# A change to a kernel

A Trainium2 kernel in raw Bass. Each change is traced through the code before it is run; then its result is given, and at the end why.

## The inputs

From the reference program:

~~~python
D_MODEL = 1024
BATCH = 1
SEQ = 256
DEPTH = 1
MIX_WIDTH = D_MODEL
MLA_WIDTH = MIX_WIDTH // 2
RET_WIDTH = MIX_WIDTH - MLA_WIDTH
MLA_HEADS = 4
MLA_NOPE_DIM = 128
MLA_ROPE_DIM = 64
MLA_QK_DIM = MLA_NOPE_DIM + MLA_ROPE_DIM
MLA_V_DIM = MLA_WIDTH // MLA_HEADS
MLA_Q_RANK = 256
MLA_KV_RANK = 128
Q_BLOCK = 128
RET_HEADS = 4
RET_HEAD_DIM = RET_WIDTH // RET_HEADS
RET_CHUNK = 128
MEM_TOKENS = 256
CROSS_HEADS = 4
CROSS_HEAD_DIM = D_MODEL // CROSS_HEADS
N_GROUPS = 4
EXPERTS_PER_GROUP = 8
N_EXPERTS = N_GROUPS * EXPERTS_PER_GROUP
TOP_K = 2
EXPERT_FF = 256
ROPE_BASE = 10000.0
EPS = 1e-6
NEG_INF = -1e30
IN_SPLITS = (MLA_Q_RANK, MLA_KV_RANK, MLA_ROPE_DIM, RET_WIDTH, RET_WIDTH, RET_WIDTH, RET_WIDTH)
IN_COLS = sum(IN_SPLITS)
DEPTH_2 = 2
HEAD_DIM = 64
FOX_HEADS = 8
FOX_WIDTH = FOX_HEADS * HEAD_DIM
POOL_GROUPS = 4
POOL_WINDOWS = (2, 4, 8, 16)
POOL_WIDTH = D_MODEL - FOX_WIDTH
POOL_GROUP_DIM = POOL_WIDTH // POOL_GROUPS
RWKV_HEADS = D_MODEL // HEAD_DIM
def setup_inputs(seed=0):
    out = dict(first_inputs(seed))
    for name, value in second_inputs(seed + 1).items():
        if name != "x":
            out[name + "_2"] = value
    return out
def setup_inputs(seed=0):
    import zlib
    import numpy as np
    out = dict(_drawn_inputs(seed))
    spreads = {}
    factors = {'mla_q_norm_g': 7.082,
     'mla_kv_norm_g': 8.0,
     'mla_q_qk_g': 8.0,
     'mla_k_qk_g': 8.0,
     'ret_gn_g': 13.815,
     'cross_norm_g': 8.0,
     'mem_norm_g': 4.01,
     'cross_q_qk_g': 4.271,
     'cross_k_qk_g': 4.673,
     'hy_f_bias_2': 21.808,
     'hy_q_gain_2': 118.944,
     'hy_k_gain_2': 123.4,
     'rw_k_k_2': 200.0,
     'rw_ln_b_2': 200.0,
     'moe_norm_g': 8.0,
     'router_b_group': 8.0,
     'router_b_expert': 8.0,
     'ffn_norm_2': 3.246,
     'hy_pool_scale_2': 33.063,
     'rw_w0_2': 3.654,
     'rw_w1_2': 8.0,
     'rw_w2_2': 8.0,
     'rw_a0_2': 2.776,
     'rw_a1_2': 3.354,
     'rw_a2_2': 3.321,
     'rw_k_a_2': 20.662,
     'rw_r_k_2': 2.979,
     'rw_ln_w_2': 44.842}
    for name, (base, spread) in spreads.items():
        noise = np.random.default_rng([zlib.crc32(name.encode()), seed]).standard_normal(out[name].shape)
        drawn = base * np.exp(spread * noise) if base else spread * noise
        out[name] = __import__('jax').numpy.asarray(drawn.astype(out[name].dtype))
    for name, factor in factors.items():
        out[name] = (out[name] * factor).astype(out[name].dtype)
    return out
~~~

## The kernel

This version passes the check below. Parts that the changes do not touch are left out, as marked.

~~~python
import itertools
from contextlib import ExitStack
import numpy as np
import concourse.bass as bass
from concourse import mybir
F32 = mybir.dt.float32
R32 = mybir.dt.float32r
I32 = mybir.dt.int32
ALU = mybir.AluOpType
ACT = mybir.ActivationFunctionType
AX = mybir.AxisListType
P = 128
S = 256
T = S // P
D = 1024
KD = D // P
# ... lines 17 to 20 left out
QK = ND + RD
IN1 = QR + KVR + RD + 4 * RW
G, EPG, FF = 4, 8, 256
FH, HD, FW = 8, 64, 512
# ... lines 25 to 27 left out
RH = D // HD
GN_EPS = 64e-5
CH = 64
GL, DL = 160, 64
CONST = {}
def _constants():
    i = np.arange(P)
    parts = {}
    parts["ident"] = np.eye(P)
    causal = np.where(i[None, :] <= i[:, None], 0.0, NEG)
    parts["cmask"] = np.concatenate([causal, np.zeros((P, P)), causal], 1)
    half = 64
    parts["invf"] = np.repeat((10000.0 ** (-np.arange(half, dtype=np.float64) / half))[None], P, 0)
    lg = np.log(1.0 - 2.0 ** (-5.0 - np.arange(H)))
    dec = np.zeros((P, H, 3, P))
    for h in range(H):
        d = i[None, :] - i[:, None]
        diag = np.where(d >= 0, np.exp(np.maximum(d, 0) * lg[h]), 0.0)
        dec[:, h, 0] = diag
        dec[:, h, 1] = np.exp((d + P) * lg[h])
        dec[:, h, 2] = diag
    parts["decay"] = (dec * P ** -0.5).reshape(P, -1)
    pool = np.zeros((P, 4, 3, P))
    j = np.arange(S)
    for g, w in enumerate(POOLS):
        m = np.where((j[:, None] <= j[None, :]) & (j[:, None] > j[None, :] - w), 1.0, 0.0)
        m = m / np.minimum(j + 1, w)[None, :] - np.eye(S)
# ... lines 55 to 57 left out
    parts["pool"] = pool.reshape(P, -1)
    sel = np.zeros((P, FH, P))
    for h in range(FH):
        sel[h, h] = 1.0
    parts["sel"] = sel.reshape(P, -1)
    parts["tri"] = (i[:, None] <= i[None, :]).astype(float)
    parts["ones"] = np.ones((P, P))
    blk = i // CH
    same = blk[:, None] == blk[None, :]
    strict = same & (i[:, None] < i[None, :])
    incl = same & (i[:, None] <= i[None, :])
# ... lines 69 to 75 stand in the diff
    parts["rwcum"] = c * (incl - half_to_mid)
    parts["rwcumx"] = c * (strict - half_to_mid)
    parts["rwends"] = np.concatenate([(c * (incl - half_to_mid))[:, CH - 1::CH], (c * half_to_mid)[:, CH - 1::CH]], 1)
    parts["eye2"] = np.concatenate([np.eye(CH)] * 2, 0)
    lv = []
    b = 1
    ic = np.arange(CH)
    while b < CH:
# ... lines 84 to 86 left out
    eye = np.eye(CH)
    parts["rwlev"] = np.concatenate([np.concatenate([eye - m for m in lv[1:]], 1)] * 2, 0)
    parts["rwlevT"] = np.concatenate([eye - lv[0].T] * 2, 0)
    parts["strictP"] = (i[:, None] < i[None, :]).astype(float)
    parts["iota"] = np.repeat(np.arange(P)[None], P, 0)
    parts["gidx"] = np.repeat(np.arange(8)[None], P, 0)
    out, at = [], 0
    for k, v in parts.items():
        CONST[k] = (at, at + v.shape[1])
        at += v.shape[1]
        out.append(v.astype(np.float32))
    return np.ascontiguousarray(np.concatenate(out, 1))
# ... lines 99 to 108 left out
def build(nc, out, phases="ABCDEFGO", **A):
    ctx = ExitStack()
    with ctx:
# ... lines 112 to 124 left out
        def sem(name):
            if name not in sems:
                sems[name] = ctx.enter_context(nc.semaphore(name))
            return sems[name]
# ... lines 129 to 137 left out
        full = {r: sem(f"full_{r}") for r in RINGS}
        moved = {r: sem(f"moved_{r}") for r in RINGS}
# ... lines 140 to 144 left out
        def fill(pe, ring, name):
            n, size = filled[ring], len(RINGS[ring])
            filled[ring] += 1
            jobs[name] = (ring, n)
            if n >= size:
                pe.wait_ge(moved[ring], moves(ring, n - size + 1))
            return RINGS[ring][n % size]
        def take(eng, ring, name):
            n = taken[ring]
            assert jobs[name] == (ring, n), (name, jobs[name], ring, n)
            taken[ring] += 1
            eng.wait_ge(full[ring], n + 1)
            return RINGS[ring][n % len(RINGS[ring])]
        def peek(eng, name):
            ring, n = jobs[name]
            eng.wait_ge(full[ring], n + 1)
            return RINGS[ring][n % len(RINGS[ring])]
        def await_moved(eng, *names):
            need = {}
            for name in names:
                ring, n = jobs[name]
                need[ring] = max(need.get(ring, 0), n + 1)
            for ring, n in need.items():
                eng.wait_ge(moved[ring], moves(ring, n))
# ... lines 169 to 172 left out
        SLOT, SLOTS, MORE = 2048, 8, 9
        WORK = 26496
        arena = sb_both("arena", SLOTS * SLOT + WORK)
        ring_w, work = arena[:, 0:SLOTS * SLOT], arena[:, SLOTS * SLOT:]
        rounded_at["ring_w"], rounded_at["work"] = rounded_at["arena"], rounded_at["arena"] + 4 * SLOTS * SLOT
# ... lines 178 to 185 left out
        def slot_view(slots, parts, kt, cols, as_rounded=False):
            if slots[0] < SLOTS:
                name, base, at = "ring_w", ring_w, slots[0] * SLOT
            elif slots[0] < 13:
                name, base, at = "work", work, EXTRA + (slots[0] - SLOTS) * SLOT
            elif slots[0] < 15:
                name, base, at = "work", work, 6144 + (slots[0] - 13) * SLOT
# ... lines 193 to 196 left out
            return base[0:parts, at:at + kt * cols].rearrange("p (k n) -> p k n", k=kt)
# ... lines 198 to 206 left out
        def unit(name, src, kt, cols, parts=P, slot=None, pieces=None):
            s = next_slot[0] if slot is None else slot
            next_slot[0] = (s + 1) % SLOTS
            views[name] = (s,), parts, kt, cols
# ... lines 211 to 222 left out
        def stream(sp, names):
            for name in names:
# ... lines 225 to 232 left out
                if name.startswith("w_ro."):
                    await_moved(sp, "Z1.0.1")
# ... lines 235 to 334 left out
        def norm_act(act, u, src, xn=xn, sq=sq, dst_stat=0, ready=None, by_row=False):
            for t in range(T):
# ... lines 337 to 341 left out
                to, x_ = xn[:, t], src[:, t]
                if by_row:
                    to, x_ = to.rearrange("q (k p) -> q p k", k=KD), x_.rearrange("q (p k) -> q p k", k=KD)
# ... lines 345 to 354 left out
        def norm_pe(pe, u, xn=xn, tiles=range(T), ring="D"):
# ... lines 356 to 367 left out
        def norm_half_dve(dve, u, gain, t, half, hT=hT, gi=0, gains=None):
# ... lines 369 to 378 left out
        def norm_linear(pe, u, name, n_cols, rings, first=True, between=None):
# ... lines 380 to 400 left out
        def part_high_act(act, name, n):
# ... lines 402 to 406 left out
            nc.scalar.copy(part_high(name, n), unit_view(f"{name}.{c}.{k0}")).then_inc(sem("w_high"), 1)
# ... lines 408 to 415 left out
        def norm_split_dve(dve, u, gain, t, gi=0, halves=range(2)):
            tok = slice(t * P, (t + 1) * P)
# ... lines 418 to 424 left out
        def rounded_linear(pe, u, name, rings, order, ahead_of={}):
            rest = range(2, parts_of(name)[-1][0] + 1)
            for c, t in order + [(c, t) for c in rest for t in range(T)]:
# ... lines 428 to 431 left out
                tok = slice(t * P, (t + 1) * P)
# ... lines 433 to 453 left out
        def row_dma(eng, name, r):
            src = A[name]
            axes = "abc"[:len(src.shape)]
            flat = src.rearrange(" ".join(axes) + " -> (" + " ".join(axes) + ")") if len(axes) > 1 else src
            eng.dma_start(rows_in[COL[name]:COL[name] + r, :], flat.rearrange("(r c) -> r c", c=P)).then_inc(sem("rows_in"), 16)
# ... lines 459 to 490 left out
            nc.tensor.transpose(ps[:, 0:NROWS], rows_in[0:NROWS, :], ident[0:NROWS, 0:NROWS]).then_inc(full["D"], 1)
        def start_dve(dve):
            ps = take(dve, "D", "cols")
            nc.vector.tensor_copy(cols[:, 0:NROWS], ps[:, 0:NROWS]).then_inc(moved["D"], 1)
# ... lines 495 to 521 left out
        def rope(eng, ve, link, x, n, half, t, scratch, step, done=None):
# ... lines 523 to 684 left out
        def mixA_act(act):
# ... lines 686 to 716 left out
            for c, w_ in ((0, 512), (1, 256)):
                ps = take(act, "A", f"uq.{c}.0")
                nc.scalar.copy(qk[:, 0, 0].rearrange("p h d -> p (h d)")[:, c * 512:c * 512 + w_], ps[:, 0:w_]).then_inc(moved["A"], 1)
            for c in range(2):
# ... lines 721 to 723 left out
                nc.scalar.copy(val[:, 0, 2 * c:2 * c + 2], v[:, :, ND:]).then_inc(moved["A"], 1)
# ... lines 725 to 731 left out
            for j in range(2):
                for kind, dst, n in (("nopeT", nopeT, P), ("ropeT", ropeT, RD)):
                    ps = take(act, "A", f"{kind}.{j}.0")
                    nc.scalar.copy(dst[0:n, j, 0:2], ps[0:n, :].rearrange("p (a b) -> p a b", a=2)).then_inc(moved["A"], 1)
# ... lines 736 to 767 left out
        def mixA_dve(dve):
# ... lines 769 to 798 left out
                nc.vector.tensor_copy(qk[:, 1, 0].rearrange("p h d -> p (h d)")[:, c * 512:c * 512 + w_], ps[:, 0:w_]).then_inc(moved["D"], 1)
# ... lines 800 to 803 left out
                nc.vector.tensor_copy(val[:, 1, 2 * c:2 * c + 2], v[:, :, ND:]).then_inc(moved["D"], 1)
# ... lines 805 to 807 left out
            for t in range(T):
                q_ = qk[:, t].rearrange("p j h d -> p (j h) d")
                s_ = scr[:, 0:8 * QK].rearrange("p (a b) -> p a b", a=8)
# ... lines 811 to 836 left out
                    nc.vector.tensor_copy(dst[0:n, j, 2:4], ps[0:n, :].rearrange("p (a b) -> p a b", a=2)).then_inc(moved["D"], 1)
# ... lines 838 to 858 left out
                nc.vector.tensor_copy(ro[:, t].rearrange("p h d -> p (h d)"), ps[:, :]).then_inc(moved["D"], 1)
# ... lines 860 to 1064 left out
        def stepT_act(act, u, i, down_done, o="", per=1):
# ... lines 1066 to 1068 left out
            nc.scalar.copy(actT[:, i % 2].rearrange("p a b -> p (a b)"), ps[:, 0:FF]).then_inc(moved["TT" + o], 1)
# ... lines 1070 to 1285 left out
        def moe_y_act(act, q):
# ... lines 1287 to 1290 left out
            for c in range(2):
                act.wait_ge(sem("down_moe"), 2 * q + c + 1)
                nc.scalar.copy(ysb[:, c * 512:(c + 1) * 512], RINGS["Y"][0][c][:, :]).then_inc(moved["Y"], 1)
# ... lines 1294 to 1322 left out
        def moe_dve(dve):
# ... lines 1324 to 1338 left out
                V.tensor_copy(logit[:, t], ps[:, 0:36]).then_inc(moved["D"], 1)
# ... lines 1340 to 1349 left out
            mine, other = bc(bias8, EPG, 3), bc(bias8, EPG, 2)
# ... lines 1351 to 1380 left out
            V.tensor_copy(place_of, by_tile).then_inc(moved["D"], 1)
            ps = take(dve, "D", "count")
            V.tensor_copy(count, ps[:, 0:NE]).then_inc(moved["D"], 1)
# ... lines 1384 to 1480 left out
        def add_swiglu(ph, u, layer, after, fenced, gu_slots=GU_SLOTS, d_slots=D_SLOTS):
# ... lines 1482 to 1497 left out
            def cut(dve, piece_no):
# ... lines 1499 to 1514 left out
                s_ = slice(piece * k, (piece + 1) * k)
                split(h[:, s_], low_slot(j)[:, s_], low_slot(j, False)[:, s_], sem(f"cut_{u}"))
            def gu3_pe(pe, i, middle):
# ... lines 1518 to 1520 left out
                tok = slice(t * P, (t + 1) * P)
# ... lines 1522 to 1601 left out
            def input_dve(dve, t):
                for half in range(2):
                    ring = "DN"[t]
                    ps = take(dve, ring, f"hT_{u}.{t}.{half}")
                    h4, tok = slice(half * 4, half * 4 + 4), slice(t * P, (t + 1) * P)
# ... lines 1607 to 1610 left out
                    split(hTh[:, h4, tok], hTl[:, h4, tok], hT[:, h4, tok], sem(f"input_cut_{u}"))
# ... lines 1612 to 1730 left out
        def fox_act(act):
# ... lines 1732 to 1757 left out
            for p in range(FH // 2):
                act.wait_ge(sem("fnmax"), p + 1)
                for h in (2 * p, 2 * p + 1):
                    for t, (lo, hi) in enumerate(((0, P), (P, 3 * P))):
# ... lines 1762 to 1784 left out
        def fox_dve(dve):
# ... lines 1786 to 1811 left out
            def turned_qk():
                dve.wait_ge(sem("zeros"), 4)
                dve.wait_ge(sem("gains_in"), 80)
                for t in range(T):
                    for j in range(2):
                        ps = take(dve, "D", f"fT.{j}.{t}")
                        v = ps[:, :].rearrange("p (k n) -> p k n", k=4)
                        s_ = slice(t * P, (t + 1) * P)
                        if j == 0:
                            V.tensor_scalar(fqz[0:HD, 0::2, s_], v[0:HD], cols[0:HD, P:P + 1], None, ALU.mult)
                            V.tensor_scalar(fqz[HD:, 1::2, s_], v[HD:], cols[HD:, P:P + 1], None, ALU.mult).then_inc(moved["D"], 1)
                        else:
                            V.tensor_scalar(fkT[:, :, s_], v, cols[:, P + 1:P + 2], None, ALU.mult).then_inc(moved["D"], 1)
# ... lines 1825 to 1840 left out
            V.tensor_scalar(ncumT[0:FH], ps[0:FH, P:3 * P], -1.0, None, ALU.mult).then_inc(moved["D"], 1)
# ... lines 1842 to 1847 left out
            def pair_scores_dve(p):
                pair = slice(2 * p, 2 * p + 2)
                for h in (2 * p, 2 * p + 1):
                    ps = take(dve, "D", f"fscore.{h}")
                    for t, (lo, hi) in enumerate(((0, P), (P, 3 * P))):
# ... lines 1853 to 1856 left out
                L(V.tensor_reduce(fst[:, 4, pair], fsc[:, pair, 0:P], AX.X, ALU.max, negate=True))
                V.tensor_reduce(fst[:, 5, pair], fsc[:, pair, P:], AX.X, ALU.max, negate=True).then_inc(sem("fnmax"), 1)
            def pair_probs_dve(p):
                pair = slice(2 * p, 2 * p + 2)
                dve.wait_ge(sem("fexp"), 4 * p + 4)
                L(V.reciprocal(fst[:, 6:8, pair], fst[:, 6:8, pair]))
                for t, (lo, hi) in enumerate(((0, P), (P, 3 * P))):
                    V.tensor_tensor(fsc[:, pair, lo:hi], fsc[:, pair, lo:hi], bc(fst[:, 6 + t, pair], hi - lo, 2),
# ... lines 1865 to 1867 left out
                V.tensor_tensor(mixT[:, p, :], ps[:, 0:S], gateT[:, p, :], ALU.mult).then_inc(moved["D"], 1)
# ... lines 1869 to 1887 left out
        k_ = view(10240, T, D)
        v_ = view(12288, T, D)
        a_ = view(14336, T, D)
        s_ = view(16384, T, D)
# ... lines 1892 to 1902 left out
        R0 = ring_w[:, 0:4 * SLOT]
        RB = ring_w[:, 4 * SLOT:8 * SLOT]
        AR = [R0[:, 0:2048].rearrange("p (q j n) -> p q j n", q=8, j=2), view(0, 8, 2, P)]
        BK = [R0[:, 2048:4096].rearrange("p (q j n) -> p q j n", q=8, j=2), view(2048, 8, 2, P)]
        NM = [R0[:, 4096:8192].rearrange("p (h n) -> p h n", h=RH), view(4096, RH, 256)]
        MV = [R0[:, 2048:3072].rearrange("p (h n) -> p h n", h=RH), view(2048, RH, HD)]
# ... lines 1909 to 1915 stand in the diff
        in_ring = lambda at: at
        in_work = lambda at: SLOTS * SLOT + at
        MV_AT = (in_ring(2048), in_work(2048))
        NM_AT = (in_ring(4096), in_work(4096))
        RT_AT = in_ring(4 * SLOT)
        YI_AT = tuple(in_ring(4 * SLOT + 1024 * (1 + t)) for t in range(T))
        def two_blocks(w, first, second):
            one = arena[w, first:first + HD]
            return bass.AP(tensor=one.tensor, offset=one.offset, ap=[one.ap[0], [second - first, 2], [1, HD]])
        HALVES = (slice(0, CH), slice(CH, P))
# ... lines 1926 to 1930 left out
        NP_ = RH // 2
        if "F" in phases:
            FWORK = work[:, 20480:23552]
            lw1, la1 = (FWORK[:, o:o + KD * DL].rearrange("p (k n) -> p k n", k=KD) for o in (0, 512))
            lw2, la2 = FWORK[:, 1024:2048], FWORK[:, 2048:3072]
            def key_units(name, w):
                for i, (c, k0) in enumerate(((0, 0), (0, 4), (1, 0), (1, 4))):
# ... lines 1938 to 1945 left out
            key_units("w_rv", dram2("rw_w_v_2"))
# ... lines 1947 to 1950 left out
            for i, (c, k0) in enumerate(((0, 0), (0, 4), (1, 0), (1, 4))):
# ... lines 1952 to 1955 left out
        KEYS = ("w_rk", "w_rr", "w_rv")
# ... lines 1957 to 1959 left out
        x_high = {"w_rk": view_r(18432, KD, S), "w_rr": rounded4("const", pool_at), "w_rv": view_r(18432, KD, S)}
        x_low = {"w_rk": view_r(6144, KD, S), "w_rr": view_r(4096, KD, S), "w_rv": view_r(6144, KD, S)}
# ... lines 1962 to 1964 left out
        def w_count(name, c, k0):
            return COUNT_FROM["w_rk"] + 4 * KEYS.index(name) + QUARTERS.index((c, k0)) + 1
        def high_act(act, name, c, k0):
            _, _, slots, value = units[unit_at[f"{name}.{c}.{k0}"]]
            act.wait_ge(arrived[slots[0]], value)
            if name == "w_rk":
                act.wait_ge(sem("down_f0"), 16 + 2 * QUARTERS.index((c, k0)))
            nc.scalar.copy(w_high(name, c, k0), unit_view(f"{name}.{c}.{k0}")).then_inc(sem("w_high"), 1)
# ... lines 1973 to 1977 left out
        def key_linear(pe, name, rings, x_ready, second=None):
            order = [(0, 0), (1, 0), (0, 1), (1, 1)] if second is not None else [(0, 0), (0, 1), (1, 0), (1, 1)]
            for c, t in order:
                if second is not None and (c, t) == (1, 0):
                    second()
                tok = slice(t * P, (t + 1) * P)
                ps = fill(pe, rings[t], f"{name}.{c}.{t}")
                for k in range(KD):
# ... lines 1986 to 1991 left out
                    mm = three_passes(ps[:, :], (x_high[name][:, k, tok], x_low[name][:, k, tok]),
# ... lines 1993 to 1997 left out
        def rwkv_pe(pe):
# ... lines 1999 to 2018 left out
            for i, (name, lowT) in enumerate((("lw", wlow), ("la", alow)), 1):
# ... lines 2020 to 2032 left out
            def cumulative(t):
                for c in range(2):
                    for which in ("rwcum", "rwcumx"):
                        ps = fill(pe, "A", f"{which}.{c}.{t}")
                        nc.tensor.matmul(ps[:, :], C(which), s_[:, t, c * 512:(c + 1) * 512],
# ... lines 2038 to 2040 left out
            for t in range(T):
                for q in range(NP_):
                    o = (q * T + t) * 4
                    sq_ = s_[:, t, q * P:(q + 1) * P]
                    mm = nc.tensor.matmul(ps[:, o:o + 4], sq_, C("rwends"), start=True, stop=True)
            mm.then_inc(full["D"], 1)
            key_linear(pe, "w_rv", "AA", lambda t, half: pe.wait_ge(sem("x_low"), COUNT_FROM["f"] + 6))
# ... lines 2048 to 2054 left out
                                 start=True, stop=False)
            for t, c, ps in gates:
                nc.tensor.matmul(ps[:, :], glow[0:GL - P, 1, t * P:(t + 1) * P],
                                 w2[0:GL - P, 1, c * 512:(c + 1) * 512], start=False, stop=True).then_inc(full["A"], 1)
            turn_pe(pe, 0)
            products_pe(pe, 0)
# ... lines 2061 to 2066 stand in the diff
            inverse_start_pe(pe, 1)
# ... lines 2068 to 2073 stand in the diff
            turn_output_pe(pe, 0)
            scan_pe(pe, 3)
            def outputs(t):
                if t:
                    turn_output_pe(pe, t)
                await_moved(pe, f"ryT.{t}.1")
# ... lines 2080 to 2084 left out
        def turn_pe(pe, t):
            pe.wait_ge(sem("hats"), t + 1)
            for g in range(4):
                for kind, (x0, x1) in (("AR", (s_, r_)), ("BK", (a_, k_))):
                    ps = fill(pe, "A", f"{kind}.{t}.{g}")
                    for q in range(2):
                        o = (2 * g + q) * P
                        for j, src in enumerate((x0, x1)):
                            mm = nc.tensor.transpose(ps[:, (2 * q + j) * P:(2 * q + j + 1) * P], src[:, t, o:o + P], ident)
                    mm.then_inc(full["A"], 1)
        def products_pe(pe, t):
            for g in range(4):
                await_moved(pe, f"BK.{t}.{g}")
                pair = [fill(pe, "D", f"NM.{t}.{g}.{par}") for par in range(2)]
                for q in range(2):
# ... lines 2100 to 2109 stand in the diff
            ps = fill(pe, ring, f"{name}.{t}.{half}")
            for h in range(8):
                for w in HALVES:
                    mm = nc.tensor.matmul(ps[w, h * HD:(h + 1) * HD], lhs(w, 8 * half + h), rhs(w, 8 * half + h),
                                          start=True, stop=True)
            mm.then_inc(full[ring], 1)
# ... lines 2116 to 2125 stand in the diff
                for r, rows in enumerate(HALVES):
                    for x, cols_ in enumerate(HALVES):
                        h = 8 * half + 2 * j + x
                        mm = nc.tensor.matmul(out(pair[r], cols_, j), lhs(rows, h), rhs(rows, h), start=True, stop=True)
                        if j == 3 and x:
                            mm.then_inc(full[ring], 1)
        def level_pe(pe, t, lv):
            E = EL[lv % 2]
            one_block = lambda ps, c, j: ps[c, j * HD:(j + 1) * HD]
            for half in range(2):
                if lv == 0:
                    await_moved(pe, f"X2.{t}.{half}")
                    blocks_pe(pe, "D", "Q0", t, half, lambda w, h: NM[t][w, h, 0:CH], lambda w, h: E[w, h])
                    blocks_pe(pe, "A", "RY0", t, half, lambda w, h: E[w, h], lambda w, h: NM[t][w, h, 0:CH])
# ... lines 2140 to 2143 left out
                if lv == LEVELS - 1:
                    blocks_pe(pe, "A", f"RY{lv}", t, half, lambda w, h: E[w, h], lambda w, h: Yi[t][w, h])
                    continue
                crossed_pe(pe, "D", f"Q{lv}.{t}", half, lambda r, h: RT[r, h], lambda r, h: E[r, h], one_block)
                if lv < LEVELS - 2:
                    crossed_pe(pe, "A", f"RY{lv}.{t}", half, lambda r, h: E[r, h],
                               lambda r, h: two_blocks(r, RT_AT + h * HD, YI_AT[t] + h * HD),
# ... lines 2151 to 2153 left out
        def chunks_pe(pe, t):
            tok = lambda x, w, h: x[w, t, h * HD:(h + 1) * HD]
            for half in range(2):
                await_moved(pe, f"RY{LEVELS - 1}.{t}.{half}", f"Mv.{t}.{half}")
                for g in (2 * half, 2 * half + 1):
                    ps = fill(pe, "A", f"UG.{t}.{g}")
                    for i in range(4):
                        h = 4 * g + i
                        for w in HALVES:
                            mm = nc.tensor.matmul(ps[w, i * P:(i + 1) * P].rearrange("p (b n) -> p b n", b=2), Yi[t][w, h],
                                                  two_blocks(w, MV_AT[t] + h * HD, in_work(16384 + t * D + h * HD)),
                                                  start=True, stop=True)
# ... lines 2166 to 2203 stand in the diff
            t, c = ch // 2, ch % 2
            await_moved(pe, f"Z1.{t}.1")
            pe.wait_ge(sem("state"), ch)
            w = HALVES[c]
            pair = [fill(pe, "D", f"yS.{ch}.{par}") for par in range(2)]
            for q in range(NP_):
                for par, p in enumerate(HALVES):
                    mm = nc.tensor.matmul(pair[par][w, q * HD:(q + 1) * HD], HT[p, q, w], SS[p, ch % 2, q],
# ... lines 2212 to 2214 left out
            if ch < 3:
                pair = [fill(pe, "D", f"S.{ch}.{par}") for par in range(2)]
                for q in range(NP_):
                    for par, p in enumerate(HALVES):
                        mm = nc.tensor.matmul(pair[par][p, q * HD:(q + 1) * HD], WZ[p, c, q, 0:HD], SS[p, ch % 2, q],
# ... lines 2220 to 2222 left out
        def rwkv_act(act):
            norm_act(act, "f", X, ready=lambda t: await_moved(act, "y_f0") if t else act.wait_ge(sem("added_f0"), 1))
            def x_high_act(name, x, count, tok=slice(0, S), half=slice(0, KD)):
                act.wait_ge(sem("xi"), count)
                nc.scalar.copy(x_high[name][:, half, tok], x[:, half, tok]).then_inc(sem("x_high"), 1)
            for t in range(T):
                for half in range(2):
                    x_high_act("w_rk", xi[0], 2 * t + half + 1, slice(t * P, (t + 1) * P), slice(4 * half, 4 * half + 4))
# ... lines 2231 to 2233 left out
            for c in range(2):
                copy_chunk_act(act, f"w_rk.{c}.0", k_[:, 0, c * 512:(c + 1) * 512])
            for name, lowT, fn in (("lw", wlow, ACT.Tanh), ("la", alow, ACT.Copy)):
# ... lines 2237 to 2240 left out
                for c in range(2):
                    for t in range(T):
                        ps = take(act, "A", f"{name}.{c}.{t}")
                        dst = s_ if name == "lw" else a_
# ... lines 2245 to 2250 left out
            x_high_act("w_rv", xi[0], 8)
            high_act(act, "w_rv", 0, 0)
            high_act(act, "w_rv", 0, 4)
            copy_chunk_act(act, "w_rr.1.0", r_[:, 0, 512:1024])
            act.wait_ge(sem("xi"), 9)
            for t in range(T):
                if t:
                    act.wait_ge(sem("hats"), t)
                for c in range(2):
                    w = slice(c * 512, (c + 1) * 512)
# ... lines 2261 to 2265 left out
                if t == 0:
                    high_act(act, "w_rv", 1, 0)
                    high_act(act, "w_rv", 1, 4)
                    for c in range(2):
                        for t_ in range(T):
                            copy_chunk_act(act, f"w_rv.{c}.{t_}", v_[:, t_, c * 512:(c + 1) * 512])
            act.wait_ge(sem("fsum"), 1)
            nc.scalar.activation(fch, fch, ACT.Exp).then_inc(sem("fch"), 1)
            ps = take(act, "A", "glow")
            nc.scalar.activation(glow[:, 0], ps[:, 0:S], ACT.Sigmoid)
            nc.scalar.activation(glow[0:GL - P, 1], ps[0:GL - P, S:], ACT.Sigmoid).then_inc(moved["A"], 1)
            for t in range(T):
                if t:
# ... lines 2279 to 2293 stand in the diff
        def turn_act(act, t):
            for g in range(4):
# ... lines 2296 to 2306 stand in the diff
                    ps = take(act, "A", f"RY{lv}.{t}.{half}")
                    to = Yi[t] if lv else RT
                    nc.scalar.copy(flat(to[:, 8 * half:8 * half + 8]), ps[:, :]).then_inc(moved["A"], 1)
                    continue
                peek(act, f"RY{lv}.{t}.{half}.1")
                for r in range(2):
                    ps = take(act, "A", f"RY{lv}.{t}.{half}.{r}")
                    if lv < LEVELS - 2:
                        nc.scalar.copy(turned_blocks(half, r, YI_AT[t]),
                                       ps[:, :].rearrange("p (b j n) -> p b j n", b=2, j=4)).then_inc(moved["A"], 1)
                    else:
                        nc.scalar.copy(Yi[t][:, 8 * half + r:8 * half + 8:2],
                                       ps[:, 0:256].rearrange("p (j n) -> p j n", j=4)).then_inc(moved["A"], 1)
# ... lines 2320 to 2326 stand in the diff
        def rwkv_pool(pool):
            norm_pool(pool, "f")
            L = links["pool"]
            pool.wait_ge(sem("rstd_f"), T)
            nc.gpsimd.memset(wlow[HD:HD + 1], 1.0).then_inc(sem("low_ones"), 1)
# ... lines 2332 to 2346 left out
        def rwkv_rows(sp):
            for i, name in enumerate(("rw_k_k_2", "rw_k_a_2", "rw_r_k_2", "rw_ln_w_2", "rw_ln_b_2")):
                src = A[name] if name != "rw_r_k_2" else A[name].rearrange("a h d -> a (h d)")
                sp.dma_start(rows5[:, i], src.to_broadcast([P, D])).then_inc(sem("rows5_in"), 16)
        def rwkv_dve(dve):
            L, V = links["dve"], nc.vector
            def shift(i, tiles=range(T), half=slice(0, KD)):
                if i >= 2:
                    peek(dve, ("w_rk.1.1", "lwlow", "lalow", "w_rr.1.1")[i - 2])
                mu = ORDER[i][1]
                tok = slice(tiles[0] * P, (tiles[-1] + 1) * P)
                for k in range(KD)[half]:
                    last = V.scalar_tensor_tensor(xi[i % 2][:, k, tok], dxT[:, k, tok], col("rw_mu_2", 1, 8 * mu + k),
                                                  hT[:, k, tok], ALU.mult, ALU.add)
                last.then_inc(sem("xi"), 1)
            def x_low_dve(name, x, count, tok=slice(0, S), half=slice(0, KD)):
                dve.wait_ge(sem("x_high"), count)
                V.tensor_tensor(x_low[name][:, half, tok], x[:, half, tok], x_high[name][:, half, tok].bitcast(F32),
                                ALU.subtract).then_inc(sem("x_low"), 1)
            halves = slice(0, 4), slice(4, 8)
            for t in range(T):
                first = max(1, t * P)
                for half in range(2):
# ... lines 2370 to 2374 left out
                    L(V.tensor_tensor(dxT[:, hk, first:(t + 1) * P], hT[:, hk, first - 1:(t + 1) * P - 1],
                                      hT[:, hk, first:(t + 1) * P], ALU.subtract))
                    shift(0, (t,), hk)
                for half in range(2):
                    x_low_dve("w_rk", xi[0], 2 * t + half + 1, slice(t * P, (t + 1) * P), halves[half])
# ... lines 2380 to 2385 left out
            for c in range(2):
                copy_chunk_dve(dve, f"w_rk.{c}.1", k_[:, 1, c * 512:(c + 1) * 512])
# ... lines 2388 to 2398 left out
            x_low_dve("w_rv", xi[0], 5)
            low_dve(dve, "w_rv", 0, 0)
            low_dve(dve, "w_rv", 0, 4)
            copy_chunk_dve(dve, "w_rr.1.1", r_[:, 1, 512:1024])
            shift(5)
            low_dve(dve, "w_rv", 1, 0)
            low_dve(dve, "w_rv", 1, 4)
            ps = take(dve, "D", "fraw")
            V.tensor_copy(fraw.rearrange("p q t c -> p (q t c)"), ps[:, 0:64]).then_inc(moved["D"], 1)
# ... lines 2408 to 2414 left out
            h16 = lambda v: v.rearrange("p (h d) -> p h d", h=RH)
            await_moved(dve, "w_rk.1.0", "w_rk.1.1", "w_rr.1.0", "w_rr.1.1", "la.1.1")
            for t in range(T):
                r, k, a, s = r_[:, t], k_[:, t], a_[:, t], s_[:, t]
# ... lines 2419 to 2432 left out
                peek(dve, "fraw")
# ... lines 2434 to 2438 left out
            peek(dve, "g.1.1")
# ... lines 2440 to 2457 left out
            moments_dve(dve, 1, range(RH))
# ... lines 2459 to 2463 left out
                V.tensor_tensor(x_, x_, ps[:, :], ALU.add).then_inc(moved["D"], 1)
# ... lines 2465 to 2471 left out
                V.tensor_tensor(x_, x_, ps[:, :], ALU.add).then_inc(moved["D"], 1)
# ... lines 2473 to 2478 left out
        def products_dve(dve, t):
            V = nc.vector
            for half in range(2):
                for g in (2 * half, 2 * half + 1):
                    for par in range(2):
                        ps = take(dve, "D", f"NM.{t}.{g}.{par}")
                        V.tensor_tensor(NM[t][:, 4 * g + par:4 * g + 4:2], ps[:, :].rearrange("p (h n) -> p h n", h=2),
                                        bc(C("rwmask"), 2, 1), ALU.mult).then_inc(moved["D"], 1)
                await_moved(dve, f"NM.{t}.{2 * half + 1}.1")
                h8 = slice(8 * half, 8 * half + 8)
                links["dve"](V.tensor_tensor(NM[t][:, h8, 0:CH], NM[t][:, h8, 0:CH], bc(C("eye2"), 8, 1), ALU.add))
                V.tensor_tensor(Yi[t][:, h8], NM[t][:, h8, 0:CH], bc(C("rwlevT"), 8, 1), ALU.mult).then_inc(sem("Y2"), 1)
        def level_dve(dve, t, lv):
            V = nc.vector
            E, mask = EL[(lv + 1) % 2], C("rwlev")[:, lv * CH:(lv + 1) * CH]
# ... lines 2494 to 2496 left out
                    V.tensor_tensor(E[:, 8 * half:8 * half + 8], eight(ps), bc(mask, 8, 1), ALU.mult).then_inc(moved["D"], 1)
# ... lines 2498 to 2502 left out
        def chunks_dve(dve, t):
            V = nc.vector
            for half in range(2):
                q4 = slice(4 * half, 4 * half + 4)
                for c, w in enumerate(HALVES):
                    ps = take(dve, "D", f"HW{c}.{t}.{half}")
# ... lines 2509 to 2514 stand in the diff
        def first_state_dve(dve):
            await_moved(dve, "Z1.0.1")
            dve.wait_ge(sem("fch"), 1)
            nc.vector.tensor_tensor(SS[:, 1], WZ[:, 0, :, HD:], bc(fch[:, 0], HD, 2), ALU.mult).then_inc(sem("state"), 1)
        def scan_dve(dve, ch):
            V = nc.vector
            t, c = ch // 2, ch % 2
            w = HALVES[c]
            await_moved(dve, f"y.{t}.1")
            for par in range(2):
                ps = take(dve, "D", f"yS.{ch}.{par}")
                y = r_[w, t].rearrange("p (q x d) -> p q x d", q=NP_, x=2)[:, :, par]
                V.tensor_tensor(y, y, ps[w, :].rearrange("p (q d) -> p q d", q=NP_), ALU.add).then_inc(moved["D"], 1)
            if ch < 3:
                for par, p in enumerate(HALVES):
                    ps = take(dve, "D", f"S.{ch}.{par}")
# ... lines 2531 to 2540 left out
        def variance_dve(dve, t):
            for h in range(RH):
# ... lines 2543 to 2545 left out
        bn_y = rst[:, 12:18].rearrange("p a b -> p (a b)").rearrange("p (h s) -> p h s", h=RH)
        mv_y = [rst[:, a:a + 2].rearrange("p a b -> p (a b)").rearrange("p (h s) -> p h s", h=RH) for a in (18, 20)]
        gated_bias = [k_[:, 0], a_[:, 0]]
        def gates_pool(pool):
            L = links["pool"]
            h16 = lambda v: v.rearrange("p (h d) -> p h d", h=RH)
            await_moved(pool, "Z1.0.1", "g.1.1")
            for t in range(T):
                b = gated_bias[t]
                L(nc.gpsimd.tensor_tensor(h16(b), h16(v_[:, t]), bc(rst[:, 4 + t], HD, 2), ALU.mult))
# ... lines 2556 to 2559 left out
        def group_norm(link, e, t, rstd_ready):
            h16 = lambda v: v.rearrange("p (h d) -> p h d", h=RH)
# ... lines 2562 to 2575 left out
        def sp_stream(sp):
# ... lines 2577 to 2586 left out
            if "F" in phases:
                at, rows = unit_at["lora"], unit_at["w_rv.0.0"]
# ... lines 2589 to 2591 left out
                peek(sp, "la.1.1")
# ... lines 2593 to 2631 left out
def kernel(**inputs):
# ... lines 2633 to 2636 left out
    for name, a in list(inputs.items()) + [("const_table", CONSTANTS)]:
        a = np.ascontiguousarray(a)
# ... lines 2639 to 2646 left out
~~~

## The check

Each version is built for the chip and then run in the instruction-level simulator with its race detector on. The run must end, and the outputs must be finite and agree with the reference within bounds. A version can fail by a data race, a semaphore race, a deadlock, NaN or inf, wrong values, a read of memory that it has not written, or a refusal by the build. The simulator fills memory that was never written with NaN and refuses most reads of bytes that still belong to an earlier tile. The race detector takes semaphore waits and drains, with what follows from them, as order. Queue order serves between TensorE's matmuls and transposes, except in the row-tile case below; on another engine it does not order a compute instruction's write after an earlier compute instruction's read, whatever the distance. It also counts as data races, when nothing orders them, two engines on one PSUM bank and 32-partition quadrant, reads included; two matmuls from different row tiles of one tiling mode into one bank and quadrant; and two Pool instructions in which different Q7 cores both read or both write the same 16 partitions, the cores being counted from each operand's start partition. A wait on an engine's compute instruction covers its earlier compute instructions. Most reads of SBUF or PSUM bytes last written under another tensor's name are refused, padding included.

## Change 1, to the kernel above

~~~diff
--- before.py
+++ after.py
@@ -69,7 +69,7 @@
     ii = i % CH
     strict_c = ii[:, None] < np.arange(CH)[None, :]
     incl_c = ii[:, None] <= np.arange(CH)[None, :]
-    parts["rwmask"] = np.concatenate([-1.0 * strict_c, incl_c, strict_c, incl_c], 1).astype(float)
+    parts["rwmask"] = np.concatenate([-1.0 * strict_c, strict_c, incl_c, incl_c], 1).astype(float)
     mid = blk * CH + CH // 2 - 1
     half_to_mid = (same & (i[:, None] <= mid[None, :])).astype(float)
     c = -np.exp(-0.5)
@@ -1909,7 +1909,10 @@
         RT = RB[:, 0:1024].rearrange("p (h n) -> p h n", h=RH)
         Yi = [RB[:, 1024 * (1 + t):1024 * (2 + t)].rearrange("p (h n) -> p h n", h=RH) for t in range(T)]
         EL = [RB[:, o:o + 1024].rearrange("p (h n) -> p h n", h=RH) for o in (3072, 4096)]
-        UG = RB[:, 4096:6144].rearrange("p (h n) -> p h n", h=RH)
+        UG = RB[:, 4096:5120].rearrange("p (h n) -> p h n", h=RH)
+        UV = [x.rearrange("p (h n) -> p h n", h=RH) for x in (RB[:, 5120:6144], work[:, 22528:23552])]
+        BKEY = [[x.rearrange("p (h n) -> p h n", h=RH) for x in (first, work[:, 3072:4096])]
+                for first in (R0[:, 3072:4096], s_[:, 0])]
         HT = RB[:, 6144:7168].rearrange("p (q n) -> p q n", q=8)
         SS = RB[:, 7168:8192].rearrange("p (b q n) -> p b q n", b=2, q=8)
         WZ = view(20480, 2, 8, P)
@@ -2061,6 +2064,8 @@
             inverse_start_pe(pe, 0)
             for lv in range(LEVELS):
                 level_pe(pe, 0, lv)
+                if lv == 0:
+                    values_pe(pe, 0)
             turn_pe(pe, 1)
             products_pe(pe, 1)
             chunks_pe(pe, 0)
@@ -2068,6 +2073,7 @@
             for lv in range(LEVELS):
                 level_pe(pe, 1, lv)
                 if lv == 0:
+                    values_pe(pe, 1)
                     scan_pe(pe, 1)
             chunks_pe(pe, 1)
             scan_pe(pe, 2)
@@ -2100,10 +2106,11 @@
                     for j in range(2):
                         for w in HALVES:
                             for par, p in enumerate(HALVES):
-                                o = 256 * q + P * j
-                                mm = nc.tensor.matmul(pair[par][w, o:o + P].rearrange("p (x n) -> p x n", x=2),
-                                                      BK[t][p, 2 * g + q, j, w], AR[t][p, 2 * g + q, :, w],
-                                                      start=True, stop=True)
+                                c = HALVES.index(w)
+                                to = HALVES[1 - c] if j else w
+                                four = pair[par][to, 256 * q:256 * q + 256].rearrange("p (x n) -> p x n", x=4)
+                                mm = nc.tensor.matmul(four[:, j:3 + c:2 + c - j], BK[t][p, 2 * g + q, j, w],
+                                                      AR[t][p, 2 * g + q, :, w], start=True, stop=True)
                                 if q and j and w is HALVES[1]:
                                     mm.then_inc(full["D"], 1)
         def blocks_pe(pe, ring, name, t, half, lhs, rhs):
@@ -2116,10 +2123,19 @@
         def inverse_start_pe(pe, t):
             for half in range(2):
                 await_moved(pe, f"NM.{t}.{2 * half + 1}.1")
-                blocks_pe(pe, "A", "Mv", t, half, lambda w, h: NM[t][w, h, 2 * CH:3 * CH],
-                          lambda w, h: v_[w, t, h * HD:(h + 1) * HD])
                 pe.wait_ge(sem("Y2"), 2 * t + half + 1)
                 blocks_pe(pe, "A", "X2", t, half, lambda w, h: Yi[t][w, h], lambda w, h: C("eye2")[w])
+        def values_pe(pe, t):
+            pe.wait_ge(sem("swapped"), (32, 192)[t])
+            for half in range(2):
+                ps = fill(pe, "A", f"Mv.{t}.{half}")
+                for i in range(8):
+                    h = 8 * half + i
+                    for c, w in enumerate(HALVES):
+                        other = HALVES[1 - c]
+                        mm = nc.tensor.matmul(ps[w, i * HD:(i + 1) * HD], NM[t][other, h, CH:2 * CH], UV[c][other, h],
+                                              start=True, stop=True)
+                mm.then_inc(full["A"], 1)
         def crossed_pe(pe, ring, name, half, lhs, rhs, out):
             pair = [fill(pe, ring, f"{name}.{half}.{r}") for r in range(2)]
             for j in range(4):
@@ -2166,38 +2182,32 @@
                     mm.then_inc(full["A"], 1)
             for half in range(2):
                 await_moved(pe, f"UG.{t}.{2 * half + 1}")
-                ps = fill(pe, "A", f"y.{t}.{half}")
-                for i in range(8):
-                    h = 8 * half + i
-                    o = slice(i * HD, (i + 1) * HD)
-                    for w in HALVES:
-                        nc.tensor.matmul(ps[w, o], NM[t][w, h, CH:2 * CH], UG[w, h, 0:HD], start=True, stop=False)
-                    for w in HALVES:
-                        mm = nc.tensor.matmul(ps[w, o], NM[t][w, h, 3 * CH:], tok(v_, w, h), start=False, stop=True)
-                mm.then_inc(full["A"], 1)
                 pair = [fill(pe, "D", f"HW{c}.{t}.{half}") for c in range(2)]
                 for q in range(4):
                     for c, w in enumerate(HALVES):
                         for par, p in enumerate(HALVES):
                             h = 8 * half + 2 * q + par
-                            mm = nc.tensor.matmul(pair[c][p, q * P:(q + 1) * P].rearrange("p (b n) -> p b n", b=2),
-                                                  UG[w, h, HD:],
-                                                  two_blocks(w, NM_AT[t] + h * 256 + CH, in_work(14336 + t * D + h * HD)),
+                            mm = nc.tensor.matmul(pair[c][p, q * P:(q + 1) * P].rearrange("p (b n) -> p b n", b=2), UG[w, h],
+                                                  two_blocks(w, NM_AT[t] + h * 256 + (2 + c) * CH, in_work(14336 + t * D + h * HD)),
                                                   start=True, stop=True)
                             if q == 3 and par:
                                 mm.then_inc(full["D"], 1)
+            pe.wait_ge(sem("swapped"), 96 * (t + 1))
+            for half in range(2):
+                ps = fill(pe, "A", f"y.{t}.{half}")
+                for i in range(8):
+                    h = 8 * half + i
+                    for c, w in enumerate(HALVES):
+                        mm = nc.tensor.matmul(ps[w, i * HD:(i + 1) * HD], NM[t][:, h, (2 + c) * CH:(3 + c) * CH], UV[c][:, h],
+                                              start=True, stop=True)
+                mm.then_inc(full["A"], 1)
                 pair = [fill(pe, "D", f"Z{c}.{t}.{half}") for c in range(2)]
                 for q in range(4):
-                    for c, w in enumerate(HALVES):
+                    for c in range(2):
                         for par, p in enumerate(HALVES):
                             h = 8 * half + 2 * q + par
-                            nc.tensor.matmul(pair[c][p, q * HD:(q + 1) * HD], tok(a_, w, h), UG[w, h, 0:HD],
-                                             start=True, stop=False)
-                    for c, w in enumerate(HALVES):
-                        for par, p in enumerate(HALVES):
-                            h = 8 * half + 2 * q + par
-                            mm = nc.tensor.matmul(pair[c][p, q * HD:(q + 1) * HD], tok(k_, w, h), tok(v_, w, h),
-                                                  start=False, stop=True)
+                            mm = nc.tensor.matmul(pair[c][p, q * HD:(q + 1) * HD], BKEY[t][c][:, h], UV[c][:, h],
+                                                  start=True, stop=True)
                             if q == 3 and par:
                                 mm.then_inc(full["D"], 1)
         def scan_pe(pe, ch):
@@ -2279,15 +2289,24 @@
                     act.wait_ge(sem("hats"), 2)
                 for c in range(2):
                     copy_chunk_act(act, f"g.{c}.{t}", g_[:, t, c * 512:(c + 1) * 512])
+            swapped_values_act(act, 0)
             turn_act(act, 0)
             inverse_start_act(act, 0)
             for lv in range(LEVELS):
                 level_act(act, 0, lv)
+                if lv == 0:
+                    values_act(act, 0)
             turn_act(act, 1)
+            swapped_keys_act(act, 0)
             chunks_act(act, 0)
+            peek(act, "Z1.0.1")
+            swapped_values_act(act, 1)
+            swapped_keys_act(act, 1)
             inverse_start_act(act, 1)
             for lv in range(LEVELS):
                 level_act(act, 1, lv)
+                if lv == 0:
+                    values_act(act, 1)
             chunks_act(act, 1)
         def flat(x):
             return x.rearrange("p h n -> p (h n)")
@@ -2296,11 +2315,23 @@
                 for kind, to in (("AR", AR), ("BK", BK)):
                     ps = take(act, "A", f"{kind}.{t}.{g}")
                     nc.scalar.copy(to[t][:, 2 * g:2 * g + 2].rearrange("p q j n -> p (q j n)"), ps[:, :]).then_inc(moved["A"], 1)
+        def swapped_values_act(act, t):
+            await_moved(act, "w_rv.1.1")
+            for c, w in enumerate(HALVES):
+                act.dma_start(flat(UV[c][HALVES[1 - c]]), v_[w, t]).then_inc(sem("swapped"), 16)
+        def swapped_keys_act(act, t):
+            peek(act, f"NM.{1}.3.1")
+            for c, w in enumerate(HALVES):
+                act.dma_start(flat(BKEY[t][c][w]), a_[w, t]).then_inc(sem("swapped"), 16)
+                act.dma_start(flat(BKEY[t][c][HALVES[1 - c]]), k_[w, t]).then_inc(sem("swapped"), 16)
+        def values_act(act, t):
+            for half in range(2):
+                ps = take(act, "A", f"Mv.{t}.{half}")
+                nc.scalar.copy(flat(MV[t][:, 8 * half:8 * half + 8]), ps[:, :]).then_inc(moved["A"], 1)
         def inverse_start_act(act, t):
             for half in range(2):
-                for name, to in (("Mv", MV[t]), ("X2", EL[0])):
-                    ps = take(act, "A", f"{name}.{t}.{half}")
-                    nc.scalar.copy(flat(to[:, 8 * half:8 * half + 8]), ps[:, :]).then_inc(moved["A"], 1)
+                ps = take(act, "A", f"X2.{t}.{half}")
+                nc.scalar.copy(flat(EL[0][:, 8 * half:8 * half + 8]), ps[:, :]).then_inc(moved["A"], 1)
         def level_act(act, t, lv):
             for half in range(2):
                 if lv in (0, LEVELS - 1):
@@ -2320,7 +2351,10 @@
         def chunks_act(act, t):
             for g in range(4):
                 ps = take(act, "A", f"UG.{t}.{g}")
-                nc.scalar.copy(flat(UG[:, 4 * g:4 * g + 4]), ps[:, :]).then_inc(moved["A"], 1)
+                u, both = slice(4 * g, 4 * g + 4), ps[:, :].rearrange("p (h b n) -> p h b n", h=4, b=2)
+                for c, w in enumerate(HALVES):
+                    nc.scalar.copy(UV[c][w, u], both[w, :, 0])
+                nc.scalar.copy(UG[:, u], both[:, :, 1]).then_inc(moved["A"], 1)
             for half in range(2):
                 ps = take(act, "A", f"y.{t}.{half}")
                 nc.scalar.copy(r_[:, t, 512 * half:512 * half + 512], ps[:, :]).then_inc(moved["A"], 1)
@@ -2509,6 +2543,8 @@
                     v = ps[:, :].rearrange("p (q n) -> p q n", q=4)
                     V.tensor_tensor(HT[:, q4, w], v[:, :, 0:HD], AR[t][:, q4, 1, w], ALU.add)
                     V.tensor_tensor(WZ[:, c, q4, 0:HD], v[:, :, HD:], bc(C("eye2"), 4, 1), ALU.add).then_inc(moved["D"], 1)
+            for half in range(2):
+                q4 = slice(4 * half, 4 * half + 4)
                 for c in range(2):
                     ps = take(dve, "D", f"Z{c}.{t}.{half}")
                     V.tensor_copy(WZ[:, c, q4, HD:], ps[:, 0:256].rearrange("p (q n) -> p q n", q=4)).then_inc(moved["D"], 1)
~~~

### Trace

1. Hunks in order.
 - `rwmask` blocks become [-strict, strict, incl, incl].
 - `UG` shrinks to RB 4096:5120. New `UV` sits at RB 5120:6144 and work 22528:23552. New `BKEY` uses R0 3072:4096, `s_[:, 0]` and work 3072:4096.
 - PE: `values_pe` is called after level 0 of each tile; `products_pe` writes its blocks through a stepped view; `Mv` leaves `inverse_start_pe`; `chunks_pe` runs HW for both halves, then waits on `swapped`, then y and Z with 128-row contraction.
 - ACT: new DMAs count on `swapped`, `values_act` is new, and UG is copied in three pieces.
 - DVE: Z is taken after both HW halves.

2. Does the stepped slice `four[:, j:3+c:2+c-j]` cover every block exactly once?
 - c=0, j=0: 0:3:2, blocks 0 and 2, rows 0-63.
 - c=0, j=1: 1:3:1, blocks 1 and 2, rows 64-127.
 - c=1, j=0: 0:4:3, blocks 0 and 3, rows 64-127.
 - c=1, j=1: 1:4:2, blocks 1 and 3, rows 0-63.
 Rows 0-63 receive {0,2,1,3} and rows 64-127 receive {1,2,0,3}. Each block is written once, so DVE reads no unwritten PSUM. Each first block is an A product and wants strict (negative for B in block 0, positive for K in block 1); each second is an R product and wants incl. The mask uses `ii = i % CH`, so crossing halves keeps it right.

3. Do row tiles collide there? `pair[par]` is fed only from rows `p` of the same `par`, so each bank sees one row tile. The increment is on q=1, j=1, w=HALVES[1], the last matmul into each bank. The Trainium skill's TensorE page says matmuls complete in program order, so that increment covers the bank.

4. `values_pe`: output `w` takes `NM[t][other, h, CH:2*CH]` against `UV[c][other, h]`. For c=0, K·A of chunk 0 lies in rows 64-127, block 1, and V of chunk 0 is sent to `UV[0][HALVES[1]]`. For c=1 both lie in rows 0-63. Row tile 1 writes only partitions 0-63 and row tile 0 only 64-127, so no bank × quadrant gets both. NM is fully moved by the two waits in `inverse_start_pe`.

5. y and Z algebra.
 - For chunk 0, NM block 2 holds B·R above K·R; `UV[0]` holds U above V. One 128-row product gives both old terms.
 - For chunk 1, block 3 has K·R above B·R and `UV[1]` has V above U.
 - `BKEY[t][c][w]` is `a_` and the other half is `k_`, aligned with U and V.
 - HW reads `(2 + c) * CH` at rows w: block 2 for rows 0-63, block 3 for rows 64-127, both B·R.
 - UG's PSUM is (h, b, n), b=0 from MV and b=1 from `s_`; the ACT copies send b=0 to UV and b=1 to UG. The shapes are 64 × 4 × 64 and 128 × 4 × 64.
 - Every group is start and stop in one matmul, so no open accumulation can lose its bits.

6. Semaphore `swapped`, with DMAs of 16 each: values 0 gives 32, keys 0 gives +64 = 96, values 1 gives 128, keys 1 gives 192. The waits are 32, 96, 192, 192. Could keys 0 satisfy the wait for 32 early? They are issued after `peek(act, "NM.1.3.1")`, and PE fills that after `values_pe(pe, 0)` has passed its wait. Could values 1 satisfy 96? They are issued after `peek(act, "Z1.0.1")`, which follows the wait for 96. 192 is the total. Every wait needs the exact total issued.

7. Are DMA sources ready and left alone? `v_` is covered by `await_moved(act, "w_rv.1.1")`. For `a_` and `k_`, ACT has already passed `act.wait_ge(sem("hats"), 2)`. The Pool overwrites `k_[:, 0]` and `a_[:, 0]` as `gated_bias` after `Z1.0.1` is moved. That count follows PE's wait for 96, so the tile 0 source reads have landed. Tile 1 DMAs read `k_[:, 1]`, `a_[:, 1]` and `v_[:, 1]`, which the printed Pool lines do not write.

8. Is the first write of UV safe?
 - `UV[1]` lies on `la2` (FWORK 2048:3072). Its matmuls precede w_rv on PE, and w_rv has completed; a gate weight left there would also be finished, because ACT has taken `g.1.1`.
 - `UV[0]` is the upper half of slot 6; w_rv is complete. It begins at 5120, where EL[1] ends, so levels do not touch it. WZ ends at 22528, exactly where `UV[1]` begins.
 The placement of `rows5` and the small statistics is left out; nothing printed puts them here.

9. Is BKEY safe?
 - R0 3072:4096 and work 3072:4096 are the upper halves of BK[0] and BK[1]. `NM.1.3.1` being full proves both products finished. MV stops at 3072 in each.
 - Tile 1 rewrites work 3072:4096 only after `Z1.0.1` is full, so Z of tile 0 has read it.
 - w_ro waits for `Z1.0.1` moved, and tile 1 uses no R0 block: `BKEY[1][0]` is `s_[:, 0]`.
 - Last PE reads of `s_[:, 0]` are UG of tile 0, before Z1.0.1. Whether omitted gate or norm lines use it as scratch is not visible.

10. Reuse of UV and UG for tile 1: V halves are overwritten after the peek of `Z1.0.1`, the last tile 0 reader. U halves are overwritten after UG.1 is full, later still. UG overlaps EL[1], last read by RY5; PE order puts that before UG is full. The two unsignalled UV copies precede the UG copy with `moved["A"]`, and a wait on that covers them. PE waits for `UG.t.3` before y.

11. Ring order and deadlock.
 - A: X2.0, X2.1, RY0.0, RY0.1, Mv.0, Mv.1 on both sides; later UG 0-3, y.0, y.1 on both.
 - D: HW0.0, HW1.0, HW0.1, HW1.1, then Z0.0, Z1.0, Z0.1, Z1.1 on both, so `take` assertions hold.
 - ACT's peek of NM.1.3.1 follows `turn_act(act, 1)`, which PE needs for those products.
 - ACT's peek of Z1.0.1 follows its own UG and y copies and the keys DMAs; PE then needs only DVE. No cycle forms.

12. Legality: both DMA sides are 64 partitions by 1024, dim 0 being the partition; `flat` joins contiguous dims. TensorE outputs stay in one bank (N at most 128). The new PSUM reads are on ACT, fp32. All new names are views of the arena, written under it before reading.

13. Nothing printed fails. The riskiest new access is the tile 1 keys DMA into `s_[:, 0]`, closed on the PE side by `peek(act, "Z1.0.1")`, with only omitted scratch uses in doubt. Next is the early V DMA into slot 6, closed by `await_moved(act, "w_rv.1.1")` after the gate copies. The forecast is a pass.

Verdict before the run: it passes the check (chance of passing: 82 in 100).

### Result

The version passed the check. It also gave the right result on a Trainium2 chip.

## Why change 1 passed

A near version failed with a data race:

~~~text
RaceCondition: Single-core race (core 0)
WRITE(arena) without proper synchronization with prior op WRITE(arena) that updates swapped to 144, but this WRITE only waited on swapped >= 96. Both are SDMA packets (numbered per (queue, engine) ring, over the whole run, in the order their producers registered them): prior is packets on HWDGE queue of Activation (qActDynamicHW) engines 0,1,2,3,4,5,6,7,8,9,10,11,12,13,14,15 (#13 on engine 0); current is packets on HWDGE queue of SP (qSPDynamicHW) engines 0,1,2,3,4,5,6,7,8,9,10,11,12,13,14,15 (#230 on engine 0): different DMA queues, and nothing but a waited semaphore orders packets across que [cut]
[cut]
~~~

From that version to this one:

~~~diff
--- before.py
+++ after.py
@@ -1912,5 +1912,6 @@
         UG = RB[:, 4096:5120].rearrange("p (h n) -> p h n", h=RH)
         UV = [x.rearrange("p (h n) -> p h n", h=RH) for x in (RB[:, 5120:6144], work[:, 22528:23552])]
-        BKEY = [x.rearrange("p (h n) -> p h n", h=RH) for x in (R0[:, 3072:4096], work[:, 3072:4096])]
+        BKEY = [[x.rearrange("p (h n) -> p h n", h=RH) for x in (first, work[:, 3072:4096])]
+                for first in (R0[:, 3072:4096], s_[:, 0])]
         HT = RB[:, 6144:7168].rearrange("p (q n) -> p q n", q=8)
         SS = RB[:, 7168:8192].rearrange("p (b q n) -> p b q n", b=2, q=8)
@@ -2206,5 +2207,5 @@
                         for par, p in enumerate(HALVES):
                             h = 8 * half + 2 * q + par
-                            mm = nc.tensor.matmul(pair[c][p, q * HD:(q + 1) * HD], BKEY[c][:, h], UV[c][:, h],
+                            mm = nc.tensor.matmul(pair[c][p, q * HD:(q + 1) * HD], BKEY[t][c][:, h], UV[c][:, h],
                                                   start=True, stop=True)
                             if q == 3 and par:
@@ -2316,4 +2317,5 @@
                     nc.scalar.copy(to[t][:, 2 * g:2 * g + 2].rearrange("p q j n -> p (q j n)"), ps[:, :]).then_inc(moved["A"], 1)
         def swapped_values_act(act, t):
+            await_moved(act, "w_rv.1.1")
             for c, w in enumerate(HALVES):
                 act.dma_start(flat(UV[c][HALVES[1 - c]]), v_[w, t]).then_inc(sem("swapped"), 16)
@@ -2321,6 +2323,6 @@
             peek(act, f"NM.{1}.3.1")
             for c, w in enumerate(HALVES):
-                act.dma_start(flat(BKEY[c][w]), a_[w, t]).then_inc(sem("swapped"), 16)
-                act.dma_start(flat(BKEY[c][HALVES[1 - c]]), k_[w, t]).then_inc(sem("swapped"), 16)
+                act.dma_start(flat(BKEY[t][c][w]), a_[w, t]).then_inc(sem("swapped"), 16)
+                act.dma_start(flat(BKEY[t][c][HALVES[1 - c]]), k_[w, t]).then_inc(sem("swapped"), 16)
         def values_act(act, t):
             for half in range(2):
~~~

The easiest break was tile 1's swapped keys. `stream` starts `w_ro.` loads after `await_moved(sp, "Z1.0.1")`, and these likely land in the ring slots of `R0`. At that same point ACT, after `peek(act, "Z1.0.1")`, issues tile 1's keys.

The near version put `BKEY[0]` at `R0[:, 3072:4096]` for both tiles. Its count runs 32 (values 0), 96 (keys 0), 128 (values 1), then 144 with the first keys DMA of tile 1, into `BKEY[0][w]`. The message names exactly that: an Activation-queue write that raises `swapped` to 144, against an SP-queue write that had only waited for 96. The SP write is likely the `w_ro.` load.

Here `for first in (R0[:, 3072:4096], s_[:, 0])` sends tile 1's block to `s_[:, 0]`, whose last printed PE reads are tile 0's UG products, before `Z1.0.1`. Tile 0's R0 block is read by the Z products before that release.

The deciding rule is in the message, and the Trainium skill's DMA page agrees: DMAs on different queues are ordered only by a waited completion semaphore. The added `await_moved(act, "w_rv.1.1")` orders ACT's own `v_` copies before the DMA reads them; its absence alone was not run.

The trace in hindsight. The forecast was right. Step 9 decided it: "w_ro waits for `Z1.0.1` moved, and tile 1 uses no R0 block", which is the near version's fault seen from the repaired side. Step 6's totals recount to 32, 96, 128 and 192, and the message's 144 fits between the last two. Step 7 covers the other added line, the wait before reading `v_`.

Step 8 left the placement of `rows5` open, step 9 possible scratch use of `s_[:, 0]` in left-out lines, and step 10 took the last level as RY5 although `LEVELS` is not printed. The pass settles the first two for the checker, and the chip gave the right result.

To carry over. When a change keeps writing a buffer for a later tile, check whether another queue's weight stream is already released into those bytes by the earlier tile's last read, and compare the semaphore value it waited for with the value the later DMA produces.
